# A change to a kernel

A Trainium2 kernel in raw Bass. Each change is traced through the code before it is run; then its result is given, and at the end why.

## The inputs

From the reference program:

~~~python
D_MODEL = 1024
BATCH = 1
SEQ = 512
DEPTH = 1
D_PLE = 256
HEAD_DIM = 64
ROPE_DIM = HEAD_DIM // 4
ROPE_THETA = 500000.0
N_HEADS_A = 8
N_HEADS_B = 8
WIDTH_A = N_HEADS_A * HEAD_DIM
WIDTH_B = N_HEADS_B * HEAD_DIM
N_IDX_HEADS = 8
IDX_DIM = 64
TOPK_MAX = 256
Q_BLOCK = 128
EPS = 1e-6
NEG = -1e30
SPLITS = (WIDTH_A, HEAD_DIM, HEAD_DIM, WIDTH_A,
          N_IDX_HEADS * IDX_DIM, IDX_DIM, N_IDX_HEADS,
          WIDTH_B, WIDTH_B, WIDTH_B, N_HEADS_B, WIDTH_B)
D_IN = sum(SPLITS)
DEPTH_2 = 2
GRID_W = 64
CTX_LEN = 256
D_MIX = D_MODEL
BRANCH_W = D_MIX // 2
A_HEADS = 8
A_QK = BRANCH_W // (2 * A_HEADS)
A_V = 2 * A_QK
CONV_W = 3
C_HEADS = 8
C_HEAD_DIM = BRANCH_W // C_HEADS
NA_KH = 8
NA_KW = 16
D_GROUPS = 8
D_GROUP_W = BRANCH_W // D_GROUPS
ROPE_BASE = 10000.0
N_EVEN = (DEPTH_2 + 1) // 2
N_ODD = DEPTH_2 // 2
EVEN_IN = 8 * BRANCH_W
ODD_IN = 6 * BRANCH_W
_drawn_inputs = setup_inputs
def setup_inputs(seed=0):
    out = dict(first_inputs(seed))
    for name, value in second_inputs(seed + 1).items():
        if name != "x":
            out[name + "_2"] = value
    return out
def setup_inputs(seed=0):
    import zlib
    import numpy as np
    out = dict(_drawn_inputs(seed))
    spreads = {}
    factors = {'g_post': 13.034,
     'g_ple': 17.108,
     'lam_a_2': 64.0,
     'subln_a_2': 34.301,
     'rpb_c_2': 38.17,
     'b_mod_2': 7.485,
     'norm_pre_2': 2.787,
     'norm_post_2': 3.896}
    for name, (base, spread) in spreads.items():
        noise = np.random.default_rng([zlib.crc32(name.encode()), seed]).standard_normal(out[name].shape)
        drawn = base * np.exp(spread * noise) if base else spread * noise
        out[name] = __import__('jax').numpy.asarray(drawn.astype(out[name].dtype))
    for name, factor in factors.items():
        out[name] = (out[name] * factor).astype(out[name].dtype)
    return out
~~~

## The kernel

This version passes the check below. Parts that the changes do not touch are left out, as marked.

~~~python
from contextlib import ExitStack
import numpy as np
import concourse.bass as bass
from concourse import mybir
F32 = mybir.dt.float32
F32R = mybir.dt.float32r
ALU = mybir.AluOpType
ACT = mybir.ActivationFunctionType
AX = mybir.AxisListType
P = 128
S = 512
L = 256
D = 1024
NK = D // P
ST = S // P
LT = L // P
HEADS = 8
TOPK = S // 4
EPS = 1e-6
NEG = -1e30
TAKEN = -3e38
IDX_SCALE = HEADS ** -0.5 * 64 ** -0.5
LAM_INIT = 0.8 - 0.6
ROOM = 4
STREAM = (
# ... lines 26 to 33 left out
MODS = [(l, i) for l in range(2) for i in range(6)]
HOSTS = ("ga", "gb", "ma0", "ma1", "mb0", "mb1", "wo0", "wo1", "pg0", "pg1", "gn", "ud")
GUEST = {host: mod for host, mod in zip(HOSTS, MODS)}
UNITS = {}
# ... lines 38 to 40 left out
    UNITS[_name] = list(range(_n, _n + _step * _k, _step))
# ... lines 42 to 44 left out
N_UNITS = _n
N_GRANULES = N_UNITS // 4
COL = {}
# ... lines 48 to 53 left out
N_COLS = _c
SQ = {n: i for i, n in enumerate(("ident", "causal", "perm_a", "perm_e", "ones_blk", "dft_c", "dft_s"))}
# ... lines 56 to 59 left out
    def swap(partner):
        m = np.zeros((P, P))
        m[partner, i] = 1.0
        return m
# ... lines 64 to 90 left out
def lay_out(a):
# ... lines 92 to 121 left out
    def put(name, v):
        v = np.asarray(v)
        cols[:v.shape[0], COL[name][0]:COL[name][1]] = v
# ... lines 125 to 132 left out
    put("subln", np.tile(np.asarray(a["subln_a_2"][0]), 2)[:, None])
# ... lines 134 to 158 left out
class Attention:
    def __init__(self, tiles, keys, maps, wide):
        self.tiles, self.keys, self.maps, self.wide = tiles, keys, maps, wide
        self.duos = [(pair, t) for pair in range(HEADS // 2) for t in range(tiles)]
        self.steps = 2 * len(self.duos)
    def tile(self, i):
        return self.duos[i // 2][1]
    def next_preps(self, i):
        pair, at = divmod(i, 2 * self.tiles)
        at -= 2 * self.tiles - 2 if self.maps == 2 else 2
        return (pair + 1, at) if at in (0, 1) and pair + 1 < HEADS // 2 else None
def build(nc, dram, out):
    with ExitStack() as ctx:
        def sb(name, shape, dt=F32):
            return ctx.enter_context(nc.sbuf_tensor(name, shape, dt))
        def sem(name):
            return ctx.enter_context(nc.semaphore(name))
        XH, XL = (sb(n, [P, NK, S], F32R) for n in ("x_high", "x_low"))
        CH, CL = (sb(n, [P, NK, L], F32R) for n in ("ctx_high", "ctx_low"))
        BH, BL = (sb(n, [P, 4, S], F32R) for n in ("b_high", "b_low"))
        KH, KL = (sb(n, [P, 4, S + L], F32R) for n in ("k_high", "k_low"))
        QM = sb("q_masked", [P, 4, 2, S], F32R)
        CT = sb("decay", [HEADS, 2, S], F32R)
        MASKR = sb("mask_r", [P, 2, P], F32R)
        WH, WL = (sb(n, [P, ROOM, 512], F32R) for n in ("w_high", "w_low"))
        RAW = sb("w_raw", [P, 2, 4, 512])
        MX = sb("mod_x", [P, NK, 4], F32R)
        SQC = sb("squares_sb", [P, len(SQ), P])
        TAB = sb("tables_sb", [P, 2, S])
        COLS = sb("cols_sb", [P, N_COLS])
        SEL = sb("sel_sb", [4, 2 + 2 * P])
        SM = sb("small", [P, 96])
        MC = sb("mod_cols", [P, 2, 16, 2])
        MROW, GROW = (sb(n, [4, 2, 512]) for n in ("mod_rows", "gate_rows"))
        LAM = sb("lam_sb", [P, 4 * 32])
        AR_COLS = 12352
        AR = sb("arena", [P, AR_COLS])
        CHA, CLA = (t[:, :, :].rearrange("p (a two) n -> p a (two n)", two=2) for t in (CH, CL))
        def arena(at, *shape):
            n = int(np.prod(shape))
            assert at + n <= AR_COLS, (at, shape)
            v = AR[:, at:at + n]
            if len(shape) == 2:
                v = v.rearrange("p (a b) -> p a b", a=shape[0])
            if len(shape) == 3:
                v = v.rearrange("p (a b c) -> p a b c", a=shape[0], b=shape[1])
            return v
        PS = ctx.enter_context(nc.psum_tensor("psum", [P, 8 * 512], F32))
        BANK = [PS[:, 512 * b:512 * b + 512] for b in range(8)]
        square = lambda name: SQC[:, SQ[name], :]
        col = lambda name, k=0: COLS[:, COL[name][0] + k:COL[name][0] + k + 1]
# ... lines 210 to 212 left out
        raw_in = [sem(f"raw_in{s}") for s in range(2)]
        w_hi, w_lo, w_used = sem("w_hi"), sem("w_lo"), sem("w_used")
        named = {}
        def sig(name):
            if name not in named:
                named[name] = sem(name)
            return named[name]
        def tile_in(t):
            return sig(f"x_in{t}" if t < ST else f"ctx_in{t - ST}")
        before, begun = {}, {}
        def stage(kind, name, n):
            if (kind, name) not in begun:
                begun[kind, name] = before.get(kind, 0)
                before[kind] = begun[kind, name] + n
            return sig(kind), begun[kind, name]
        fills, count, turn = {}, [0] * 8, [0]
        unit_done = {}
        def filled(eng, key):
            b, n = fills[key]
            eng.wait_ge(bank_full[b], n + 1)
            return BANK[b]
        def consumed(eng, key):
            b, n = fills[key]
            eng.wait_ge(bank_free[b], n + 1)
        def frees(ins, key):
            ins.then_inc(bank_free[fills[key][0]], 1)
        block = ctx.enter_context(nc.Block())
        def unit_ring_free(eng, u):
            if u >= ROOM:
                eng.wait_ge(*unit_done[u - ROOM])
        feat = [("f", j, P * j, P * j + P) for j in range(4)]
        tok = [("t", t, 0, 512) for t in range(ST)]
        featc = [("fc", j, L * j, L * j + L) for j in range(2)]
        tokc = [("tc", t, 0, 512) for t in range(LT)]
        SPEC = {"keys": [("f", 0, 0, P), ("f", 1, P, 2 * P)] + [("t", t, 256, 328) for t in range(ST)]
# ... lines 248 to 253 left out
        ATT = {
# ... lines 255 to 257 left out
            "dc": Attention(tiles=LT, keys=lambda t: L, maps=2, wide=L),
            "n": Attention(tiles=ST, keys=lambda t: S + L, maps=1, wide=S + L),
        }
        PREPS = {}
        n = 0
        for name, a in (("i", None), *ATT.items()):
            PREPS[name] = n
            n += HEADS * (a.maps if a else 1)
        def prep_of(name, head, m=0):
            maps = 1 if name == "i" else ATT[name].maps
            return PREPS[name] + head * maps + m
        slot_of = lambda prep: prep % 4
        def score_bank(a, i, m):
            if a.maps == 1:
                return i % 4 if a.wide <= 512 else 2 * (i % 2)
            return 2 * m if a.wide > 512 else 2 * (i % 2) + m
        A_X = arena(0, ST, D)
        A_JUNK = arena(4096, D)
        A_MASK = arena(0, 1280)
        A_QA = arena(1280, 4, S)
        A_QB = arena(3328, 4, S)
        A_VB = arena(5376, 4, S)
        A_VW = arena(7424, 4, 72)
        A_WI = arena(7712, 4, 8)
        A_QI = arena(7744, 4, S)
        A_SCW = arena(7744, 3, S)
        A_SC = arena(9792, 3, S)
        A_R = arena(11328, 2, S)
        A_KF = arena(3328, 2, S)
        A_F = arena(5376, 3, S)
        A_P = arena(7744, 4, S)
        A_PT = arena(9792, 4, 512)
        mask_at = lambda t: 64 * t * (t + 1)
        ROPE_A = ([(A_KF[:, i, :], ("keys", i)) for i in range(2)]
                  + [(q[:, j, :], (c, j)) for c, q in (("qi", A_QI), ("qa", A_QA)) for j in range(4)])
        def pt_at(name, d, hh, c0, w):
            places = A_PT if name in "ab" else N_PT if name == "n" else E_PT
            return places[:, 2 * (d % 2) + hh, c0:c0 + w]
        A_G = arena(8192, 4, S)
        M_MG = arena(0, 16, S)
        M_O = arena(0, ST, D)
        M_X = arena(4096, ST, D)
        M_PIN = arena(8192, ST, 256)
        M_TMP = arena(8192, 2, S)
        M_GPOST = arena(9216 + 1024, D)
        M_GPLE = arena(10240 + 1024, D)
        M_JUNK = QM[:, 0, :, :].rearrange("p a n -> p (a n)")
        G_TC = TAB[:, :, :]
        G_XN = arena(0, ST, D)
        G_CX = arena(9216, LT, D)
        G_X3N = [arena(c, D) for c in (3072, 4096, 5120, 0)]
        rows_of = lambda tiles: [tiles[:, t, :] for t in range(tiles.shape[1])]
        G_T = arena(8192, 4, S)
        E_QT = arena(0, 4, S)
        E_QC = arena(2048, 4, L)
        E_QCP = arena(2048, 2, S)
        E_V = arena(3072, LT + ST, 512)
        E_KF = arena(6144, 4, S)
        E_R = arena(8192, 2, S)
        E_P = arena(6144, 4, S + L)
        E_PT = arena(9216, 4, S + L)
        E_SQ = arena(6144, 6, S)
        E_RS = arena(3072, 6, S)
        E_G = arena(9216, 4, S)
        E_Z, E_ZC = arena(3072, 4, S), arena(5120, 4, L)
        E_Y, E_YC = arena(6144, 4, S), arena(8192, 4, L)
        E_ZCP, E_YCP = arena(5120, 2, S), arena(8192, 2, S)
        pair = lambda t: t.rearrange("p (a n) -> p a n", a=2)
        E_ROW = arena(3072, 2, D)
        E_BROW, E_NROW = arena(9216, D), arena(10240, D)
        E_O = arena(6144, ST + LT, D)
        E_X = arena(0, 3, D)
        ROPE_E = [(E_QT[:, j, :], ("e_q", j)) for j in range(4)] + [(E_KF[:, j, :], ("e_k", j)) for j in range(4)]
        N_QT = arena(0, 4, S)
        N_V = arena(2048, ST + LT, 512)
        N_B = arena(5120, 2, 14 * 64)
        N_P = arena(6912, 3, S + L)
        N_PT = arena(9216, 4, S + L)
        N_GD = arena(2048, 4, S)
        N_F = arena(4096, 8, S)
        N_Y = arena(8192, 4, S)
        N_G = arena(10240, 4, S)
        N_ROW = arena(2048, D)
        N_BROW, N_NROW = arena(4096, D), arena(5120, D)
        N_O = arena(8192, ST, D)
        N_X = arena(3072, 3, D)
        gate_row = lambda layer, i: (MROW if layer else GROW)[:, i % 2, :]
        PAIR_BIAS = lambda h: N_B[:, h % 2, :]
        qm_last = {}
        IDENT_R, CAUSAL_R = MASKR[:, 0, :], MASKR[:, 1, :]
        @block.tensor
        def _(pe):
            def open_bank(key, b):
                fills[key] = (b, count[b])
                if count[b]:
                    pe.wait_ge(bank_free[b], count[b])
                if b in tied:
                    pe.wait_ge(*tied.pop(b))
                count[b] += 1
                return BANK[b]
            def open_two(key, b):
                open_bank(key, b)
                if count[b + 1]:
                    pe.wait_ge(bank_free[b + 1], count[b + 1])
                tied[b + 1] = (bank_free[b], count[b])
                return PS[:, 512 * b:512 * b + 1024]
            def next_bank(key):
                turn[0] += 1
                return open_bank(key, (turn[0] - 1) % 8)
            def fills_bank(mm, key):
                mm.then_inc(bank_full[fills[key][0]], 1)
            used, tied = [0], {}
            by_k = lambda hi, lo, n: [(hi[:, k, :], lo[:, k, :]) for k in range(n)]
            X, C, B, CA, MXS = (by_k(*p) for p in ((XH, XL, NK), (CH, CL, NK), (BH, BL, 4), (CHA, CLA, 4), (MX, MX, NK)))
            split = lambda name: lambda k: pe.wait_ge(sig(name), k + 1)
            turned = lambda name: lambda k: consumed(pe, (name, k))
            due = []
            def unit(chunk, k, x, c=None):
                units, spec = UNITS[chunk], SPEC[chunk]
                u = units[k]
                pe.wait_ge(w_hi, u + 1)
                pe.wait_ge(w_lo, u + 1)
                wh, wl = WH[:, u % ROOM, :], WL[:, u % ROOM, :]
                for i, (kind, j, a, b) in enumerate(spec):
# ... lines 382 to 413 left out
            def turn_due():
                while due:
                    layer, i = due.pop()
                    consumed(pe, (f"mod{layer}_{i}", 0))
                    acc = next_bank(("modT", layer, i))
                    for j in range(4):
                        mm = pe.matmul(acc[:, 2 * j:2 * j + 2], MROW[:, i % 2, P * j:P * j + P], SEL[:, 0:2],
                                       start=True, stop=True)
                    fills_bank(mm, ("modT", layer, i))
            def gemm(chunk, x, c=None, ready=None):
                n = len(UNITS[chunk])
                for k in range(n):
                    if ready:
                        ready(k)
                    unit(chunk, k, x, c)
                    if chunk in GUEST:
                        unit("mod%d_%d" % GUEST[chunk], k, MXS)
                    if k == min(3, n - 2):
                        turn_due()
                if chunk in GUEST and GUEST[chunk][1] < 4:
                    due.append(GUEST[chunk])
            def turns(name, tiles, src, n_k):
                for k in range(n_k):
                    acc = next_bank((name, k))
                    for t in range(tiles):
                        mm = pe.transpose(acc[:, P * t:P * t + P], src[t][:, P * k:P * k + P], ident)
                    fills_bank(mm, (name, k))
            def turn_pairs(name, src):
                for p in range(NK // 2):
                    acc = next_bank((name, p))
                    for k in range(2):
                        for t in range(LT):
                            c = L * k + P * t
                            mm = pe.transpose(acc[:, c:c + P], src[:, t, P * (2 * p + k):P * (2 * p + k) + P], ident)
                    fills_bank(mm, (name, p))
            def rotate(name, tiles, perm):
                for i, (q, src) in enumerate(tiles):
                    consumed(pe, src)
                    acc = next_bank((name, i))
                    fills_bank(pe.matmul(acc[:, :], square(perm), q, start=True, stop=True), (name, i))
            def scores(key, bank, prep, t, kh, kl, extra=()):
                pe.wait_ge(sig("qm"), prep + 1)
                qh, ql = (QM[:, slot_of(prep), n, P * t:P * t + P] for n in range(2))
                n_keys = kh.shape[-1]
                acc = (open_bank if n_keys <= 512 else open_two)(key, bank)
                for c0 in range(0, n_keys, 512):
                    part = slice(c0, min(c0 + 512, n_keys))
                    passes = [(qh, kh[:, part], c0), (ql, kh[:, part], c0), (qh, kl[:, part], c0), *extra]
                    for n, (l, r, c) in enumerate(passes):
                        mm = pe.matmul(acc[:, c:c + r.shape[-1]], l, r, start=n == 0, stop=n == len(passes) - 1)
                fills_bank(mm, key)
                qm_last[prep] = key
            def attention(name, keys_of, v_of, p_of, pt_of, extra=lambda head, t, w: ()):
                a = ATT[name]
                lead = 1 if a.maps * a.wide > 1024 else 2
                def score(i, m):
                    if i < a.steps:
                        (pr, t), hh = a.duos[i // 2], i % 2
                        scores((name, "S", i, m), score_bank(a, i, m), prep_of(name, 2 * pr + hh, m), t,
                               *keys_of(pr, a.keys(t)), extra=extra(2 * pr + hh, t, a.keys(t)))
                def turn(i):
                    if i < 0:
                        return
                    n = a.keys(a.tile(i)) // P
                    pe.wait_ge(sig(f"{name}_p"), i + 1)
                    for c in range(0, n, 4):
                        key = (name, "T", i, c)
                        acc = open_bank(key, 4 + (i % 2 if a.wide <= 512 else c // 4))
                        for kt in range(c, min(n, c + 4)):
                            mm = pe.transpose(acc[:, P * (kt - c):P * (kt - c) + P],
                                              p_of(i)[:, P * kt:P * kt + P], ident)
                        fills_bank(mm, key)
# ... lines 486 to 550 left out
            pe.wait_ge(sig("mask_r"), 2)
            def decay(head, t, w):
                one = MASKR[0:HEADS, 0, head:head + 1].broadcast_to((HEADS, P))
                return ((one, CT[:, 0, 0:w], 0), (one, CT[:, 1, 0:w], 0), (IDENT_R, CAUSAL_R, P * t))
# ... lines 555 to 580 left out
            def gate_rows(layer):
                for i in (4, 5):
                    consumed(pe, (f"mod{layer}_{i}", 0))
                    for v in range(2 - layer):
                        key = ("modG", layer, i, v)
                        acc = next_bank(key)
                        fills_bank(pe.matmul(acc[:, :], SEL[:, 2 + P * v:2 + P * v + P], gate_row(layer, i),
                                             start=True, stop=True), key)
# ... lines 589 to 637 left out
                    consumed(pe, (f"dft{i}", j))
                acc = next_bank(("fmix", j))
                pe.matmul(acc[:, :], square("dft_c"), N_F[:, j, :], start=True, stop=False)
                fills_bank(pe.matmul(acc[:, :], square("dft_s"), N_F[:, 4 + j, :], start=False, stop=True),
                           ("fmix", j))
            gate_rows(1)
            mixed = [(KH[:, k, 0:S], KL[:, k, 0:S]) for k in range(4)] + X[4:]
            gemm("oo0", mixed, ready=split("nix_lo"))
            gemm("oo1", mixed)
        @block.gpsimd
        def _(pool):
            for u in range(N_UNITS):
                g = u // 4
                if u % 4 == 0:
                    pool.wait_ge(raw_in[g % 2], 16 * (g // 2 + 1))
                pool.wait_ge(w_hi, u + 1)
                pool.tensor_tensor(WL[:, u % ROOM, :], RAW[:, g % 2, u % 4, :],
                                   WH[:, u % ROOM, :].bitcast(F32), ALU.subtract).then_inc(w_lo, 1)
        @block.sync
        def _(sp):
            for t in range(ST):
                sp.dma_start(A_X[:, t, :], dram["x"][P * t:P * t + P, :]).then_inc(sig(f"x_in{t}"), 16)
            sp.dma_start(SQC[:, :, :], dram["squares"].rearrange("a p n -> p a n")).then_inc(sig("consts_in"), 16)
            sp.dma_start(COLS[:, :], dram["cols"]).then_inc(sig("consts_in"), 16)
            sp.dma_start(TAB[:, :, :], dram["tables"][0:2].rearrange("a p n -> p a n")).then_inc(sig("consts_in"), 16)
            sp.dma_start(SEL[:, :], dram["sel"]).then_inc(sig("consts_in"), 16)
            sp.dma_start(LAM[:, :], dram["lam"].broadcast_to((P, P))).then_inc(sig("consts_in"), 16)
            for g in range(N_GRANULES):
                if g >= 2:
                    sp.wait_ge(w_hi, 4 * (g - 1))
                    sp.wait_ge(w_lo, 4 * (g - 1))
                sp.dma_start(RAW[:, g % 2, :, :].rearrange("p a n -> p (a n)"),
                             dram["stream"][g]).then_inc(raw_in[g % 2], 16)
        SSQ, NEGMAX, ROWSUM, RINV, TOP8 = 0, 16, 24, 32, 40
        scr = lambda c, n=1: SM[:, c:c + n]
        @block.scalar
        def _(act):
            at = [0]
            def high(upto):
                while at[0] <= min(upto, N_UNITS - 1):
                    u = at[0]
                    if u % 4 == 0:
                        act.wait_ge(raw_in[(u // 4) % 2], 16 * (u // 8 + 1))
                    if u >= ROOM:
                        act.wait_ge(*unit_done[u - ROOM])
                    act.copy(WH[:, u % ROOM, :], RAW[:, (u // 4) % 2, u % 4, :]).then_inc(w_hi, 1)
                    at[0] += 1
            def ahead(chunk):
                high(UNITS[chunk][-1] + ROOM - 1)
            def link(ins):
                n = act_step[0] = act_step[0] + 1
                ins.then_inc(sig("act_step"), 1)
                act.wait_ge(sig("act_step"), n)
            act_step = [0]
            def rms(name, n, src, ready, junk, c=SSQ, width=D, each=False):
                squares_summed, b = stage("squares_summed", name, n)
                for t in range(n):
# ... lines 695 to 709 left out
            def guest_rows(host):
# ... lines 711 to 721 left out
                frees(act.copy(row, ps[0:4, :]), key)
            def prep(name, head, m, q, mask, width=S):
                p = prep_of(name, head, m)
                if p >= 4:
                    filled(act, qm_last[p - 4])
                act.activation(QM[:, slot_of(p), 0, 0:width], q, ACT.Copy, scale=mask).then_inc(sig("qm_hi"), 1)
            def x_ready(t):
                act.wait_ge(sig(f"x_in{t}"), 16)
                if t == ST - 1:
                    act.wait_ge(sig("consts_in"), 16 * 5)
# ... lines 732 to 735 left out
            for k in range(NK):
                ps = filled(act, ("xT", k))
                act.activation(XH[:, k, :], ps[:, :], ACT.Copy, scale=col("g_pre", k)).then_inc(sig("xT_hi"), 1)
            ahead("keys")
            for i in range(2):
# ... lines 741 to 748 left out
            act.wait_ge(sig("f_sum"), 1)
            act.copy(CT[:, 0, :], A_F[0:HEADS, 1, :]).then_inc(sig("ct_hi"), 1)
            for c, q, scale in (("qi", A_QI, 1.0), ("qa", A_QA, -0.125)):
                ahead(c)
# ... lines 753 to 758 left out
            def prep_i(h):
                act.wait_ge(sig("rope_a_out"), 3 + h // 2)
                prep("i", h, 0, A_QI[:, h // 2, :], col("mask2", h % 2))
# ... lines 762 to 784 left out
            def softmax(name, exps, prep_head, out):
                a = ATT[name]
                for hh in range(2):
                    prep_head(0, hh)
                for m in range(a.maps):
                    exps(0, 0, m)
                for i in range(a.steps):
                    if i + 1 < a.steps:
                        exps(i + 1, a.tile(i + 1), 0)
                    if i:
                        turned_out(name, i - 1)
                    if i + 1 < a.steps:
                        if a.maps == 2:
                            exps(i + 1, a.tile(i + 1), 1)
                        if a.next_preps(i + 1):
                            prep_head(*a.next_preps(i + 1))
                    if i % 2 and i >= 5:
                        values_out(name, (i - 5) // 2, out)
                turned_out(name, a.steps - 1)
                for d in range(len(a.duos) - 2, len(a.duos)):
                    values_out(name, d, out)
            def turned_out(name, i):
                a = ATT[name]
                d, hh = i // 2, i % 2
                if a.wide <= 512 and hh == 1:
                    return
                if d >= 2:
                    filled(act, (name, "O", d - 2))
                key, w = (name, "T", i, 0), min(a.keys(a.tile(i)), 512)
                ps = filled(act, key)
                frees(act.copy(pt_at(name, d, hh, 0, w), ps[:, 0:w]), key)
            def values_out(name, d, out):
                key = (name, "O", d)
                ps = filled(act, key)
                frees(act.copy(out(*ATT[name].duos[d]), ps[:, 0:P]), key)
# ... lines 820 to 823 left out
            def exps_a(i, t, m):
                consumed(act, ("a", "S", i, 0))
                w = P * (t + 1)
                act.activation(A_P[:, i % 4, 0:w], A_P[:, i % 4, 0:w], ACT.Exp, bias=scr(NEGMAX + i % 4), scale=-1.0,
                               accum_out=scr(ROWSUM + i % 4)).then_inc(sig("a_exp"), 1)
            def exps_b(i, t, m):
                act.wait_ge(sig("b_neg"), i + 1)
                w = P * (t + 1)
                if i >= 4:
                    filled(act, ("b", "T", i - 4, 0))
                key = ("b", "S", i, 0)
                ps = BANK[fills[key][0]]
                frees(act.activation(A_P[:, i % 4, 0:w], ps[:, 0:w], ACT.Exp, bias=scr(NEGMAX + i % 4),
                                     accum_out=scr(ROWSUM + i % 4)), key)
            def preps_a(pr, hh):
                act.wait_ge(sig("rope_a_out"), 7 + pr)
                prep("a", 2 * pr + hh, 0, A_QA[:, pr, :], col("mask2", hh))
            def preps_b(pr, hh):
                consumed(act, ("qb", pr))
                prep("b", 2 * pr + hh, 0, A_QB[:, pr, :], col("mask2", hh))
# ... lines 844 to 887 left out
            def o_ready(t):
                consumed(act, ("wo0", t))
                consumed(act, ("wo1", t))
# ... lines 891 to 906 left out
            def affine_pairs(name):
                for p in range(NK // 2):
                    consumed(act, (name, p))
                    act.copy(CH[:, 2 * p:2 * p + 2, :], pair(G_TC[:, p % 2, :])).then_inc(sig(f"{name}_hi"), 1)
# ... lines 911 to 922 left out
            def affine_split(name):
                for k in range(NK):
                    consumed(act, (name, k))
                    act.copy(XH[:, k, :], G_T[:, k % 4, :]).then_inc(sig(f"{name}_hi"), 1)
# ... lines 927 to 952 left out
            def exps_two(name):
                def f(i, t, m):
                    w, key, c = ATT[name].keys(t), (name, "S", i, m), 2 * (i % 4) + m
                    if i >= 2 and m == 0:
                        filled(act, (name, "T", i - 2, 4 if w > 512 else 0))
                    act.wait_ge(sig(f"{name}_neg"), 2 * i + m + 1)
                    b = fills[key][0]
                    frees(act.activation(E_P[:, 2 * (i % 2) + m, 0:w], PS[:, 512 * b:512 * b + w], ACT.Exp,
                                         bias=scr(NEGMAX + c), accum_out=scr(ROWSUM + c)), key)
                return f
            def preps_two(name, q, width, ready):
                def f(pr, hh):
                    ready(pr)
                    for m in range(2):
                        prep(name, 2 * pr + hh, m, q[:, pr, :], col("mask4", 2 * hh + m), width)
                return f
# ... lines 969 to 975 left out
            def gates(chunk, name, n, g, done_before):
                ahead(chunk)
                for i in range(n):
                    ps = filled(act, (chunk, i))
                    if i >= 4:
                        act.wait_ge(sig(name), i - 3)
                    elif done_before is not None:
                        act.wait_ge(sig(done_before[0]), done_before[1] - 3 + i)
                    act.activation(g[:, i % 4, :], ps[:, :], ACT.Sigmoid).then_inc(sig(f"{name}_sig"), 1)
            gates("e_ga", "e_ga_g", 6, E_G, None)
            def high_mixed(gated, x_tiles, c_pairs):
                for p in range(2):
                    act.wait_ge(sig(gated), 5 + p)
                    for hi, q in (x_tiles[2 * p], x_tiles[2 * p + 1], c_pairs[p]):
                        act.copy(hi, q).then_inc(sig("mix_hi"), 1)
# ... lines 991 to 1017 left out
            def e_ready(t):
                consumed(act, ("eo0", t))
                consumed(act, ("eo1", t))
            rms("eo", ST + LT, lambda t: E_O[:, t, :], e_ready, M_JUNK, c=0)
            def x3_ready(t):
                act.wait_ge(sig("x3"), t + 1)
                if t < ST:
                    act.dma_start(dram["x3"][P * t:P * t + P, :], E_O[:, t, :]).then_inc(sig("x3_out"), 16)
                n = t + 3
                if n < ST + LT:
                    src = dram["x2"][P * n:P * n + P, :] if n < ST else dram["ctx"][P * (n - ST):P * (n - ST) + P, :]
                    act.dma_start(E_X[:, n % 3, :], src).then_inc(tile_in(n), 16)
# ... lines 1030 to 1049 left out
            def exps_n(i, t, m):
                hh = i % 2
                p, c, key = N_P[:, i % 3, :], 2 * (i % 4), ("n", "S", i, 0)
                act.wait_ge(sig("n_neg"), i + 1)
                b = fills[key][0]
                act.activation(p[:, 0:S], p[:, 0:S], ACT.Exp, bias=scr(NEGMAX + c),
                               accum_out=scr(ROWSUM + c)).then_inc(sig("n_exp"), 1)
                frees(act.activation(p[:, S:], PS[:, 512 * (b + 1):512 * (b + 1) + L], ACT.Exp, bias=scr(NEGMAX + c),
                                     accum_out=scr(ROWSUM + c + 1)), key)
                if t == ST - 1 and i // (2 * ST) + 1 < HEADS // 2:
                    h = 2 * (i // (2 * ST)) + hh
                    act.dma_start(PAIR_BIAS(h), dram["bias"][h + 2]).then_inc(sig(f"bias_in{hh}"), 16)
            def preps_n(pr, hh):
                consumed(act, ("n_q", pr))
                prep("n", 2 * pr + hh, 0, N_QT[:, pr, :], col("mask2", hh))
# ... lines 1065 to 1067 left out
            for j in range(4):
                act.wait_ge(sig("gn_g"), j + 1)
                act.copy(KH[:, j, 0:S], N_QT[:, j, :]).then_inc(sig("nix_hi"), 1)
            ahead("ud")
            for t in range(ST):
# ... lines 1073 to 1087 left out
            act.wait_ge(sig("nix_lo"), 8)
            act.dma_start(N_BROW, dram["rows"][5:6, :].broadcast_to((P, D))).then_inc(sig("gate_rows1_in"), 16)
            act.dma_start(N_NROW, dram["rows"][3:4, :].broadcast_to((P, D))).then_inc(sig("gate_rows1_in"), 16)
            act.wait_ge(sig("row1"), 2)
            for t in range(3):
                act.dma_start(N_X[:, t, :], dram["x3"][P * t:P * t + P, :]).then_inc(sig(f"x_in{t}"), 16)
            act.dma_start(N_QT[:, 0:2, :].rearrange("p a n -> p (a n)"), dram["x3"][P * 3:P * 4, :]).then_inc(sig("x_in3"), 16)
            ahead("oo0")
            for t in range(ST):
# ... lines 1097 to 1099 left out
            def n_ready(t):
                consumed(act, ("oo0", t))
                consumed(act, ("oo1", t))
# ... lines 1103 to 1108 left out
        def _(dve):
            dve_step = [0]
            def link(ins):
                dve_step[0] += 1
                ins.then_inc(sig("dve_step"), 1)
                dve.wait_ge(sig("dve_step"), dve_step[0])
            def root_of(name, n, t, c=SSQ):
                root_made, b = stage("root_made", name, n)
                dve.wait_ge(root_made, b + t + 1)
                link(dve.reciprocal(scr(c + t), scr(c + t)))
            def rms(name, n, c=SSQ, width=D):
                root_made, b = stage("root_made", name, 1)
                dve.wait_ge(root_made, b + 1)
                link(dve.reciprocal(scr(c, n), scr(c, n)))
            weighed = [0]
            def weigh(name, n, tile, gain):
                squares_summed, b = stage("squares_summed", name, n)
                for t in range(n):
                    dve.wait_ge(squares_summed, b + t + 1)
                    dve.tensor_tensor(tile(t), tile(t), gain(t), ALU.mult).then_inc(sig("weighed"), 1)
                weighed[0] += n
            def add_normed(t, o, x, out, name, c=SSQ):
                if t == 0:
                    dve.wait_ge(sig("weighed"), weighed[0])
                dve.scalar_tensor_tensor(out, o, scr(c + t), x, ALU.mult, ALU.add).then_inc(sig(name), 1)
            def prep(name, head, m, q, mask, width=S):
                p = prep_of(name, head, m)
                dve.wait_ge(sig("qm_hi"), p + 1)
                qm = QM[:, slot_of(p), :, 0:width]
                dve.scalar_tensor_tensor(qm[:, 1, :], q, mask, qm[:, 0, :].bitcast(F32), ALU.mult,
                                         ALU.subtract).then_inc(sig("qm"), 1)
            def low(out, x, hi, hi_name, n):
                dve.wait_ge(sig(hi_name), n)
                return dve.tensor_tensor(out, x, hi.bitcast(F32), ALU.subtract)
# ... lines 1143 to 1166 left out
            link(dve.scalar_tensor_tensor(Z, Z, 0.0, W1, ALU.min, ALU.subtract))
            dve.tensor_tensor_scan(W1, W2, Z, 0.0, ALU.mult, ALU.subtract).then_inc(sig("f_sum"), 1)
            dve.wait_ge(sig("ct_hi"), 1)
            dve.tensor_tensor(CT[:, 1, :], W1, CT[:, 0, :].bitcast(F32), ALU.subtract).then_inc(sig("ct_lo"), 1)
            dve.wait_ge(sig("consts_in"), 16 * 5)
            def rope(name, i, q, r, width=S):
                link(dve.tensor_tensor(r[:, 0, :], q, TAB[:, 0, :], ALU.mult))
                ps = filled(dve, (name, i))
                frees(dve.tensor_tensor(r[:, 1, :], ps[:, :], TAB[:, 1, :], ALU.mult), (name, i))
                consumed(dve, (name, i))
                dve.tensor_tensor(q, r[:, 0, :], r[:, 1, :], ALU.add).then_inc(sig(f"{name}_out"), 1)
# ... lines 1178 to 1190 left out
            def prep_i(h):
                dve.wait_ge(sig("rope_a_out"), 3 + h // 2)
                prep("i", h, 0, A_QI[:, h // 2, :], col("mask2", h % 2))
# ... lines 1194 to 1208 left out
            def turn_of(t, ins):
                dve_step[0] += 1
                ins.then_inc(sig("dve_step"), 1)
                last[t] = dve_step[0]
            def tile_ready(t):
                dve.wait_ge(sig("dve_step"), last[t])
            dve.wait_ge(sig("idx_sum"), 3 * HEADS)
            link(dve.tensor_scalar(A_MASK[:, 0:P], square("causal"), -1.0, None, ALU.mult))
            tiles = [(t, P * (t + 1), A_SC[:, t - 1, 0:P * (t + 1)], A_SCW[:, t - 1, 0:P * (t + 1)],
# ... lines 1218 to 1225 left out
                    tile_ready(t)
                    turn_of(t, dve.match_replace(work, best, work if n else sc, TAKEN))
                if n == TOPK // 16:
                    for j in range(4):
                        ps = filled(dve, ("kb", j))
                        frees(low(KL[:, j, 0:S], ps[:, :], KH[:, j, 0:S], "kb_hi", j + 1), ("kb", j))
            for t, w, sc, work, best in tiles:
                tile_ready(t)
                link(dve.tensor_scalar(A_MASK[:, mask_at(t):mask_at(t) + w], work, TAKEN / 2, -NEG, ALU.is_gt, ALU.mult))
            def softmax(name, maxima, norm, prep_head):
                a = ATT[name]
                for hh in range(2):
                    prep_head(0, hh)
                for m in range(a.maps):
                    maxima(0, 0, m)
                for i in range(a.steps):
                    if i + 1 < a.steps:
                        maxima(i + 1, a.tile(i + 1), 0)
                    norm(i, a.tile(i))
                    if i + 1 < a.steps and a.maps == 2:
                        maxima(i + 1, a.tile(i + 1), 1)
                    if i:
                        turned_out(name, i - 1)
                    if a.next_preps(i + 1):
                        prep_head(*a.next_preps(i + 1))
                turned_out(name, a.steps - 1)
            def turned_out(name, i):
                a = ATT[name]
                d, hh, n = i // 2, i % 2, a.keys(a.tile(i))
                if a.wide <= 512 and hh == 0:
                    return
                if d >= 2:
                    filled(dve, (name, "O", d - 2))
                c = 512 if a.wide > 512 else 0
                key = (name, "T", i, c // P)
                ps = filled(dve, key)
                frees(dve.tensor_copy(pt_at(name, d, hh, c, n - c), ps[:, 0:n - c]), key)
            def max_a(i, t, m):
                key, w, p = ("a", "S", i, 0), P * (t + 1), A_P[:, i % 4, :]
                ps = filled(dve, key)
                if i >= 4:
                    filled(dve, ("a", "T", i - 4, 0))
                frees(dve.tensor_tensor_reduce(p[:, 0:w], ps[:, 0:w], A_MASK[:, mask_at(t):mask_at(t) + w], 1.0,
                                               -3 * NEG, ALU.add, ALU.min, scr(NEGMAX + i % 4)), key)
            def max_b(i, t, m):
                ps = filled(dve, ("b", "S", i, 0))
                dve.tensor_reduce(scr(NEGMAX + i % 4), ps[:, 0:P * (t + 1)], AX.X, ALU.max, negate=True)\
                   .then_inc(sig("b_neg"), 1)
            def norm(name):
                def f(i, t):
                    if name == "a":
                        dve.wait_ge(sig("a_exp"), i + 1)
                    else:
                        consumed(dve, (name, "S", i, 0))
                    p = A_P[:, i % 4, 0:P * (t + 1)]
                    link(dve.reciprocal(scr(RINV + i % 4), scr(ROWSUM + i % 4)))
                    dve.tensor_scalar(p, p, scr(RINV + i % 4), None, ALU.mult).then_inc(sig(f"{name}_p"), 1)
                return f
            def preps_of(name, q):
                def f(pr, hh):
                    prep(name, 2 * pr + hh, 0, q[:, pr, :], col("mask2", hh))
                return f
            for v, name in enumerate(("c", "c_ctx")):
                a, b = COL[name]
                sv = scr(64 + 8 * v, 8)
                dve.wait_ge(sig("c_sig"), v + 1)
                link(dve.tensor_tensor(sv, sv, COLS[:, a:b], ALU.mult))
                link(dve.tensor_copy(MX[:, :, 2 * v], sv))
                dve.tensor_tensor(MX[:, :, 2 * v + 1], sv, MX[:, :, 2 * v].bitcast(F32), ALU.subtract)\
                   .then_inc(sig("mx"), 1)
            dve.wait_ge(sig("consts_in"), 16 * 5)
# ... lines 1297 to 1318 left out
                            consumed(dve, key)
                            dve.tensor_tensor(row(v)[:, part], row(v)[:, part], nrow[:, part], ALU.mult)\
                               .then_inc(sig(f"row{layer}"), 1)
                if 3 in parts:
                    for i in (2, 3):
                        consumed(dve, ("modT", layer, i))
                    a, b = COL[f"npre{layer}"]
                    link(dve.scalar_tensor_tensor(MC[:, layer, 8:16, :], MC[:, layer, 8:16, :], 1.0,
                                                  COLS[:, a:b].unsqueeze(2).broadcast_to((P, 8, 2)), ALU.add, ALU.mult))
            softmax("a", max_a, norm("a"), preps_of("a", A_QA))
            softmax("b", max_b, norm("b"), preps_of("b", A_QB))
            for c, name, q, hi, lo in (("ga", "oa", A_QA, CHA, CLA), ("gb", "ob", A_QB, BH, BL)):
                for d in range(len(ATT[name[1]].duos)):
                    consumed(dve, (name[1], "O", d))
                for j in range(4):
                    dve.wait_ge(sig(f"{c}_sig"), j + 1)
                    frees(dve.tensor_tensor(A_G[:, j, :], A_G[:, j, :], BANK[fills[(c, j)][0]][:, :], ALU.mult), (c, j))
                    consumed(dve, (c, j))
                    dve.tensor_tensor(q[:, j, :], q[:, j, :], A_G[:, j, :], ALU.mult).then_inc(sig(f"{name}_g"), 1)
                for j in range(4):
# ... lines 1339 to 1376 left out
                def low_part(p):
                    t = slice(2 * p, 2 * p + 2)
                    low(CL[:, t, :], pair(G_TC[:, p % 2, :]), CH[:, t, :], f"{name}_hi", p + 1)\
                        .then_inc(sig(f"{name}_lo"), 1)
# ... lines 1381 to 1404 left out
            def normed_out(name, n, tiles, n_x, signal, place, c=SSQ):
                def one(t):
                    root_of(name, n, t, c)
                    dve.tensor_scalar(place(t), tiles(t), scr(c + t), None, ALU.mult)\
                       .then_inc(sig(signal if t < n_x else "c3n"), 1)
                return one
# ... lines 1411 to 1416 left out
            def affine_split(name, layer):
                def low_part(k):
                    low(XL[:, k, :], G_T[:, k % 4, :], XH[:, k, :], f"{name}_hi", k + 1).then_inc(sig(f"{name}_lo"), 1)
                for k in range(NK):
                    ps = filled(dve, (name, k))
                    if k >= 4:
                        dve.wait_ge(sig(f"{name}_lo"), k - 3)
                    frees(dve.tensor_scalar(G_T[:, k % 4, :], ps[:, :], MC[:, layer, 8 + k, 0:1], MC[:, layer, k, 0:1],
                                            ALU.mult, ALU.add), (name, k))
                    if k:
                        low_part(k - 1)
                low_part(NK - 1)
# ... lines 1429 to 1444 left out
                frees(dve.tensor_copy(E_V[:, t, :], ps[:, :]), ("e_v", ST + t))
            dve.wait_ge(sig("ke_lo"), 4)
            def max_two(name):
                def f(i, t, m):
                    key, w = (name, "S", i, m), ATT[name].keys(t)
                    filled(dve, key)
                    b = fills[key][0]
                    dve.tensor_reduce(scr(NEGMAX + 2 * (i % 4) + m), PS[:, 512 * b:512 * b + w], AX.X, ALU.max,
                                      negate=True).then_inc(sig(f"{name}_neg"), 1)
                return f
            def norm_two(name):
                def f(i, t):
                    w = ATT[name].keys(t)
                    for m in range(2):
                        consumed(dve, (name, "S", i, m))
                    c = 2 * (i % 4)
                    e = [E_P[:, 2 * (i % 2) + m, 0:w] for m in range(2)]
                    link(dve.reciprocal(scr(RINV + c, 2), scr(ROWSUM + c, 2)))
                    link(dve.tensor_scalar(e[1], e[1], scr(RINV + c + 1), scr(82), ALU.mult, ALU.mult))
                    dve.scalar_tensor_tensor(e[0], e[0], scr(RINV + c), e[1], ALU.mult, ALU.add)\
                       .then_inc(sig(f"{name}_p"), 1)
                return f
            def preps_two(name, q, width):
                def f(pr, hh):
                    for m in range(2):
                        prep(name, 2 * pr + hh, m, q[:, pr, :], col("mask4", 2 * hh + m), width)
                return f
            softmax("d", max_two("d"), norm_two("d"), preps_two("d", E_QT, S))
            softmax("dc", max_two("dc"), norm_two("dc"), preps_two("dc", E_QC, L))
            values = [E_QT[:, j, :] for j in range(4)] + [E_QCP[:, p, :] for p in range(2)]
            for name in ("d", "dc"):
                for d in range(len(ATT[name].duos)):
                    consumed(dve, (name, "O", d))
            for i, v in enumerate(values):
                dve.tensor_tensor(E_SQ[:, i, :], v, v, ALU.mult).then_inc(sig("sq"), 1)
            for i, v in enumerate(values):
                consumed(dve, ("ms", i))
                r = E_RS[:, i, :]
                link(dve.reciprocal(r, r))
                dve.scalar_tensor_tensor(v, v, scr(83), r, ALU.mult, ALU.mult).then_inc(sig("subln"), 1)
            dve.wait_ge(sig("subln"), 6)
            def gates(chunk, name, tiles, g):
                for i, q in enumerate(tiles):
                    dve.wait_ge(sig(f"{name}_sig"), i + 1)
                    gt, ps = g[:, i % 4, :], filled(dve, (chunk, i))
                    frees(dve.tensor_tensor(gt, gt, ps[:, :], ALU.mult), (chunk, i))
                    consumed(dve, (chunk, i))
                    dve.tensor_tensor(q, q, gt, ALU.mult).then_inc(sig(name), 1)
            def low_mixed(x_tiles, c_pairs, before):
                for p in range(2):
                    for n, (hi, lo, q) in enumerate((x_tiles[2 * p], x_tiles[2 * p + 1], c_pairs[p])):
                        low(lo, q, hi, "mix_hi", before + 3 * p + n + 1).then_inc(sig("mix_lo"), 1)
# ... lines 1497 to 1547 left out
            for t in range(LT):
                ps = filled(dve, ("n_v", ST + t))
                frees(dve.tensor_copy(N_V[:, ST + t, :], ps[:, :]), ("n_v", ST + t))
            def max_n(i, t, m):
                hh, pr, c = i % 2, i // (2 * ST), NEGMAX + 2 * (i % 4)
                key, p = ("n", "S", i, 0), N_P[:, i % 3, :]
# ... lines 1554 to 1562 left out
                dve.tensor_scalar(scr(c), scr(c), scr(c + 1), -1.0, ALU.max, ALU.mult).then_inc(sig("n_neg"), 1)
            def norm_n(i, t):
                consumed(dve, ("n", "S", i, 0))
                dve.wait_ge(sig("n_exp"), i + 1)
                c = 2 * (i % 4)
                link(dve.tensor_tensor(scr(RINV + c), scr(ROWSUM + c), scr(ROWSUM + c + 1), ALU.add))
                link(dve.reciprocal(scr(RINV + c), scr(RINV + c)))
                p = N_P[:, i % 3, :]
                dve.tensor_scalar(p, p, scr(RINV + c), None, ALU.mult).then_inc(sig("n_p"), 1)
            softmax("n", max_n, norm_n, preps_of("n", N_QT))
            for d in range(len(ATT["n"].duos)):
                consumed(dve, ("n", "O", d))
            gates("gn", "gn_g", [N_QT[:, j, :] for j in range(4)], N_G)
            for j in range(4):
                low(KL[:, j, 0:S], N_QT[:, j, :], KH[:, j, 0:S], "nix_hi", j + 1).then_inc(sig("nix_lo"), 1)
            for t in range(ST):
                ps = filled(dve, ("ud", t))
                frees(low(BL[:, t, :], ps[:, :], BH[:, t, :], "ud_hi", t + 1), ("ud", t))
            for i in range(4):
# ... lines 1582 to 1603 left out
INPUTS = ("stream", "x", "ctx", "p", "cols", "rows", "squares", "tables", "sel", "lam", "bias")
def kernel(**inputs):
    import concourse.bacc as bacc
    from concourse.bass_utils import run_bass_kernel_spmd
    nc = bacc.Bacc("TRN2", target_bir_lowering=False, num_devices=1)
    arrays = lay_out(inputs)
    dram = {n: nc.dram_tensor(n, arrays[n].shape, F32, kind="ExternalInput").ap() for n in INPUTS}
    for n in ("x2", "x3"):
        dram[n] = nc.dram_tensor(n + "_kept", (S, D), F32, kind="Internal").ap()
    out = nc.dram_tensor("out", (S, D), F32, kind="ExternalOutput").ap()
    build(nc, dram, out)
    r = run_bass_kernel_spmd(nc, [{n: arrays[n] for n in INPUTS}], core_ids=[0])
    return r.results[0]["out"].reshape(1, S, D)
~~~

## The check

Each version is built for the chip and then run in the instruction-level simulator with its race detector on. The run must end, and the outputs must be finite and agree with the reference within bounds. A version can fail by a data race, a semaphore race, a deadlock, NaN or inf, wrong values, a read of memory that it has not written, or a refusal by the build. The simulator fills memory that was never written with NaN and refuses most reads of bytes that still belong to an earlier tile.

## Change 1, to the kernel above

~~~diff
--- before.py
+++ after.py
@@ -226,6 +226,7 @@
                 before[kind] = begun[kind, name] + n
             return sig(kind), begun[kind, name]
         fills, count, turn = {}, [0] * 8, [0]
+        globals()["FILLS"] = fills
         unit_done = {}
         def filled(eng, key):
             b, n = fills[key]
@@ -644,15 +645,35 @@
             mixed = [(KH[:, k, 0:S], KL[:, k, 0:S]) for k in range(4)] + X[4:]
             gemm("oo0", mixed, ready=split("nix_lo"))
             gemm("oo1", mixed)
+        QUERIES = {"a": A_QA, "b": A_QB, "d": E_QT, "dc": E_QC, "n": N_QT}
         @block.gpsimd
         def _(pool):
-            for u in range(N_UNITS):
-                g = u // 4
-                if u % 4 == 0:
-                    pool.wait_ge(raw_in[g % 2], 16 * (g // 2 + 1))
-                pool.wait_ge(w_hi, u + 1)
-                pool.tensor_tensor(WL[:, u % ROOM, :], RAW[:, g % 2, u % 4, :],
-                                   WH[:, u % ROOM, :].bitcast(F32), ALU.subtract).then_inc(w_lo, 1)
+            def low_weights(first, last):
+                for u in range(first, last + 1):
+                    g = u // 4
+                    if u % 4 == 0:
+                        pool.wait_ge(raw_in[g % 2], 16 * (g // 2 + 1))
+                    pool.wait_ge(w_hi, u + 1)
+                    pool.tensor_tensor(WL[:, u % ROOM, :], RAW[:, g % 2, u % 4, :],
+                                       WH[:, u % ROOM, :].bitcast(F32), ALU.subtract).then_inc(w_lo, 1)
+            def low_queries(name):
+                for head in range(HEADS):
+                    for m in range(ATT[name].maps):
+                        p = prep_of(name, head, m)
+                        q = QUERIES[name][:, head // 2, :]
+                        mask = col("mask2", head % 2) if ATT[name].maps == 1 else col("mask4", 2 * (head % 2) + m)
+                        pool.wait_ge(sig("qm_hi"), p + 1)
+                        qm = QM[:, slot_of(p), :, 0:q.shape[-1]]
+                        pool.scalar_tensor_tensor(qm[:, 1, :], q, mask, qm[:, 0, :].bitcast(F32), ALU.mult,
+                                                  ALU.subtract).then_inc(sig("qm"), 1)
+            at = 0
+            for chunk, names in (("vb", "a b"), ("e_v", "d dc"), ("n_v", "n")):
+                last = UNITS[chunk][-1] + ROOM - 1
+                low_weights(at, last)
+                at = last + 1
+                for name in names.split():
+                    low_queries(name)
+            low_weights(at, N_UNITS - 1)
         @block.sync
         def _(sp):
             for t in range(ST):
@@ -1232,10 +1253,8 @@
             for t, w, sc, work, best in tiles:
                 tile_ready(t)
                 link(dve.tensor_scalar(A_MASK[:, mask_at(t):mask_at(t) + w], work, TAKEN / 2, -NEG, ALU.is_gt, ALU.mult))
-            def softmax(name, maxima, norm, prep_head):
+            def softmax(name, maxima, norm):
                 a = ATT[name]
-                for hh in range(2):
-                    prep_head(0, hh)
                 for m in range(a.maps):
                     maxima(0, 0, m)
                 for i in range(a.steps):
@@ -1246,8 +1265,6 @@
                         maxima(i + 1, a.tile(i + 1), 1)
                     if i:
                         turned_out(name, i - 1)
-                    if a.next_preps(i + 1):
-                        prep_head(*a.next_preps(i + 1))
                 turned_out(name, a.steps - 1)
             def turned_out(name, i):
                 a = ATT[name]
@@ -1280,10 +1297,6 @@
                     p = A_P[:, i % 4, 0:P * (t + 1)]
                     link(dve.reciprocal(scr(RINV + i % 4), scr(ROWSUM + i % 4)))
                     dve.tensor_scalar(p, p, scr(RINV + i % 4), None, ALU.mult).then_inc(sig(f"{name}_p"), 1)
-                return f
-            def preps_of(name, q):
-                def f(pr, hh):
-                    prep(name, 2 * pr + hh, 0, q[:, pr, :], col("mask2", hh))
                 return f
             for v, name in enumerate(("c", "c_ctx")):
                 a, b = COL[name]
@@ -1325,8 +1338,8 @@
                     a, b = COL[f"npre{layer}"]
                     link(dve.scalar_tensor_tensor(MC[:, layer, 8:16, :], MC[:, layer, 8:16, :], 1.0,
                                                   COLS[:, a:b].unsqueeze(2).broadcast_to((P, 8, 2)), ALU.add, ALU.mult))
-            softmax("a", max_a, norm("a"), preps_of("a", A_QA))
-            softmax("b", max_b, norm("b"), preps_of("b", A_QB))
+            softmax("a", max_a, norm("a"))
+            softmax("b", max_b, norm("b"))
             for c, name, q, hi, lo in (("ga", "oa", A_QA, CHA, CLA), ("gb", "ob", A_QB, BH, BL)):
                 for d in range(len(ATT[name[1]].duos)):
                     consumed(dve, (name[1], "O", d))
@@ -1464,13 +1477,8 @@
                     dve.scalar_tensor_tensor(e[0], e[0], scr(RINV + c), e[1], ALU.mult, ALU.add)\
                        .then_inc(sig(f"{name}_p"), 1)
                 return f
-            def preps_two(name, q, width):
-                def f(pr, hh):
-                    for m in range(2):
-                        prep(name, 2 * pr + hh, m, q[:, pr, :], col("mask4", 2 * hh + m), width)
-                return f
-            softmax("d", max_two("d"), norm_two("d"), preps_two("d", E_QT, S))
-            softmax("dc", max_two("dc"), norm_two("dc"), preps_two("dc", E_QC, L))
+            softmax("d", max_two("d"), norm_two("d"))
+            softmax("dc", max_two("dc"), norm_two("dc"))
             values = [E_QT[:, j, :] for j in range(4)] + [E_QCP[:, p, :] for p in range(2)]
             for name in ("d", "dc"):
                 for d in range(len(ATT[name].duos)):
@@ -1569,7 +1577,7 @@
                 link(dve.reciprocal(scr(RINV + c), scr(RINV + c)))
                 p = N_P[:, i % 3, :]
                 dve.tensor_scalar(p, p, scr(RINV + c), None, ALU.mult).then_inc(sig("n_p"), 1)
-            softmax("n", max_n, norm_n, preps_of("n", N_QT))
+            softmax("n", max_n, norm_n)
             for d in range(len(ATT["n"].duos)):
                 consumed(dve, ("n", "O", d))
             gates("gn", "gn_g", [N_QT[:, j, :] for j in range(4)], N_G)
~~~

### Trace

1. The hunks, in order.
   - `globals()["FILLS"] = fills` stores a dict reference in the module and touches no device state.
   - The Pool block now has `low_weights(first, last)` (RAW, WH, WL, `raw_in`, `w_hi`, `w_lo`) and `low_queries(name)` (QM low halves, A_QA, A_QB, E_QT, E_QC, N_QT, COLS, `qm_hi`, `qm`). A driver alternates the two around chunks `vb`, `e_v` and `n_v`.
   - The Vector `softmax` loses its first `prep_head` calls, its later ones and the parameter.
   - `preps_of` and the Vector `preps_two` are deleted, and the five `softmax` calls are shortened. The Vector `prep` and `prep_i` stay for name `"i"`.

2. Names at trace time. `QUERIES` is built in `build` after the arena views exist. `ATT`, `prep_of`, `slot_of`, `col` and `SM` views do not depend on block order. Pool never reads `fills`. The Scalar block keeps its own `preps_a`, `preps_b`, `preps_two` and `preps_n`, so the deleted Vector names are not theirs. On the Vector side, all five printed calls pass three arguments. Nothing is left undefined in the printed lines.

3. Prep numbering. PREPS gives i=0, a=8, b=16, d=24, dc=40, n=56, and the end is 64. Pool walks head 0..7, then m: a gives 8..15, b 16..23, d 24..39, dc 40..55, n 56..63. The Scalar engine issues heads 0 and 1, then `(pair+1, 0)` and `(pair+1, 1)`, with both m inside each head. For `a` (tiles=4, maps=1), `next_preps(i)` fires at i%8 = 2 and 3, giving heads 2,3, then 4,5, then 6,7. For `d` it fires at i%8 = 6 and 7. For `dc` (tiles=2), i%4 = 2 and 3. In each case the Scalar order equals p order, so `wait_ge(qm_hi, p + 1)` names exactly the prep Pool needs.

4. Same operands as the removed code? First trip: p=8, `A_QA[:, 0, :]`, `mask2` column 0, slot 0, width 512. Middle: p=24+2*3+1=31, head 3, m=1, `E_QT[:, 1, :]`, `mask4` column 2*1+1=3, slot 3. For `dc`, `E_QC` is arena(2048, 4, 256), so `q.shape[-1]` is 256, which is the old width L. Last: p=63, `N_QT[:, 3, :]`, `mask2` column 1, slot 3. These match the Scalar high halves, and the arithmetic is unchanged: q*mask minus the rounded high half.

5. Is the instruction legal on Pool? All operands are in SBUF: QM output, arena query, COLS `[P,1]` scalar and QM high half. The PSUM ban on GpSimd in the Trainium skill's PSUM page therefore does not apply. Pool already writes an F32R output from F32 inputs with `tensor_tensor` and `ALU.subtract` into WL. The Trainium skill does not say outright whether `scalar_tensor_tensor` with a pointer scalar is accepted on Pool. It is an elementwise op of the same nature as the one already used, and this remains a small build risk.

6. Does Pool read each q after it is written? It waits only on `qm_hi`. For `a` the Scalar engine first does `wait_ge(sig("rope_a_out"), 7 + pr)`. For `b` it does `consumed(act, ("qb", pr))`, and for `n` `consumed(act, ("n_q", pr))`. For `d` and `dc` it calls `ready(pr)`, whose body is left out, but the Scalar activation reads the very same q before its increment. Producer to Scalar to `qm_hi` to Pool is a chain of completions. COLS is covered too, because the Scalar engine waited for `consts_in` 80 in `x_ready`.

7. Who overwrites q while Pool may be reading? `values_out` writes attention results into the query tile. With d=(pr, t), it waits for `(name, "O", d)`. PE's values for that duo need both heads' scores at tile t, and those wait `qm >= prep + 1` for both heads (and both maps). Those increments come from Pool instructions that read `q[:, pr]`. So Pool's read, `qm`, PE, bank_full and the Scalar write are in order. The PE values code is partly left out, but its input is the softmax of those scores. Later Vector gating waits for every `O`.

8. QM slot reuse. For p=12 (slot 0), the Scalar engine waits `filled(act, qm_last[8])`, the last score that read prep 8. PE is in order, so both halves of slot 0 are free. `qm_hi` then reaches 13 and Pool writes the low half. At the handover, p=8 follows `qm_last[4]`, and that score waited `qm >= 5`, which covers the Vector low half of prep 4. M_JUNK overlays slot 0 with Scalar `rms` writes. They come after attention results that depend on Pool's `qm`, and before the Scalar engine's next `qm_hi`. That chain also holds.

9. Semaphore `qm` now has two incrementing engines. Could Pool's ninth increment land before the Vector's eighth and satisfy `wait_ge(qm, 8)` early? Pool's p=8 needs Scalar `qm_hi` 9. By `qm_last[4]` alone only `qm >= 5` is proven. The rest depends on what the Scalar engine waits for between `prep_i(7)` and `prep("a", 0)`, in lines partly left out (762 to 784, 820 to 823, 844 to 887). What is visible does not settle it. The `kb` banks are drained by the Vector engine only inside the top-k loop, after `wait_ge(sig("idx_sum"), 3 * HEADS)`, which follows all eight index heads' scores. The `b` keys need that. The index scores are also placed in small banks whose rectified results pass through A_R before the softmax region A_P, which shares arena columns 7744 and up with A_QI. Overwriting A_QI requires the index preps to be finished. The eight Vector increments likely precede, but the closing Scalar wait is unseen. Within Pool, increments 9 to 64 come from one engine.

10. Can the in-order Pool queue deadlock? During `low_queries("a")` and `("b")`, Pool supplies no weights past `UNITS["vb"][-1] + 3`. The Scalar `ahead(chunk)` runs `high(UNITS[chunk][-1] + ROOM - 1)`, the same bound. With `last` as vb's final unit, the Scalar engine can reach last+3 because `unit_done[last]` needs weights only through last, all of which Pool has made. The loader needs `w_lo >= 4(g-1)`. For g=(last+3)//4 this is at most last-1 units, already produced.

11. Does PE need a unit beyond last+3 before attention b ends? The Vector order is `softmax("a")`, `softmax("b")`, then the `ga`/`gb` gating, and a gate bank is freed only there. `d` and `dc` are adjacent as well, followed by `subln` and the gates. `n` is followed by `gn`. The Vector lines before `d` copy `e_v` and those before `n` copy `n_v`, agreeing with these chunks being last. STREAM and the PE sequence are left out, so the exact adjacency cannot be shown. The opposite wait, Pool stuck on weights before `low_queries`, needs Scalar and PE projection work among other work, none of which needs the queries that Pool has still to make.

12. Waits lost with the Vector preps. The removed `wait_ge(sig("qm_hi"), p + 1)` protected only the operands of the deleted Vector preps. Vector maxima wait with `filled`, norms with `consumed` or `a_exp`, and copies wait on T and O banks. In `max_a`, overwriting A_P slot i%4 still waits for `("a", "T", i - 4, 0)`. No remaining Vector line used the deleted wait to guard its operands.

13. Weighing. Pool's read of q and its write of the QM low half are the riskiest accesses. The `qm_hi` wait, backed by `filled(act, qm_last[p - 4])`, closes the write, and PE's `wait_ge(sig("qm"), prep + 1)` closes the later overwrite. Residual risks, in order, are a hang if a chunk sits between `vb` and attention b, a semaphore race at the 8-to-9 handover, and a refusal of the Pool instruction. None is shown by a printed line, so the forecast is a pass.

Verdict before the run: it passes the check (chance of passing: 80 in 100).

### Result

The version was refused by the build.

~~~text
ValueError: I-9812: Engine Pool is invalid for TensorScalarPtr instruction. Must be DVE. A scalar_tensor_tensor runs only on the Vector engine (DVE), and the compiler refuses the program. Use nc.vector.scalar_tensor_tensor
  line 1622, in kernel: build(nc, dram, out)
  line 649, in build: @block.gpsimd
  line 675, in _: low_queries(name)
  line 667, in low_queries: pool.scalar_tensor_tensor(qm[:, 1, :], q, mask, qm[:, 0, :].bitcast(F32), ALU.mult,
~~~

## Trying a fix

The build refuses a TensorScalarPtr instruction on engine Pool, saying that `scalar_tensor_tensor` runs only on the Vector engine. Lines 675 and 667 are the driver's `low_queries(name)` and the added `pool.scalar_tensor_tensor(...)`. The first refused call is `low_queries("a")`, p=8. Step 5 accepted it by analogy with the `tensor_tensor` of `low_weights` and left only a small risk. The opcode itself is barred, so all 56 calls from that one line share the fault.

The repair can form `q * mask - high` on Pool by `tensor_tensor` alone, with the mask broadcast. The product must stay F32 until the subtraction, or its low part is rounded away. A completion wait must separate the two instructions. Returning the work to Vector would undo the change.

~~~diff
--- before.py
+++ after.py
@@ -665,6 +665,10 @@
                         pool.wait_ge(sig("qm_hi"), p + 1)
                         qm = QM[:, slot_of(p), :, 0:q.shape[-1]]
-                        pool.scalar_tensor_tensor(qm[:, 1, :], q, mask, qm[:, 0, :].bitcast(F32), ALU.mult,
-                                                  ALU.subtract).then_inc(sig("qm"), 1)
+                        product = qm[:, 1, :].bitcast(F32)
+                        pool.tensor_tensor(product, q, mask.broadcast_to((P, q.shape[-1])),
+                                           ALU.mult).then_inc(sig("pool_step"), 1)
+                        pool.wait_ge(sig("pool_step"), p - PREPS["a"] + 1)
+                        pool.tensor_tensor(qm[:, 1, :], product, qm[:, 0, :].bitcast(F32),
+                                           ALU.subtract).then_inc(sig("qm"), 1)
             at = 0
             for chunk, names in (("vb", "a b"), ("e_v", "d dc"), ("n_v", "n")):
~~~

Both instructions are now Pool `tensor_tensor`, a form `low_weights` already uses. The F32 view keeps the product unrounded, and the second write gives PE its F32R low half. `pool_step` counts 1 to 56 as p goes 8 to 63, and `qm` still rises once per prep, after both operations. New risks are an F32 write into an F32R tile, the broadcast input and one more semaphore. The 8-to-9 handover and the queue order remain partly unseen, yet a pass is likelier. Chance of passing: 77 in 100.

The patched version was refused by the build.

~~~text
DOES NOT COMPILE: [INTERNAL_ERROR] [NCC_INLA001] Unhandled exception with message: === BIR verification failed ===
Reason: Instruction output is consumed by FP32r matmult I-550 but is not rounded to FP32r
Instruction: I-9812
Opcode: TensorTensor
Instruction Source: (TensorTensor: I-9812)Source Kernel "kernel:"File "kernel.py",line 668
Output index: 0
Argument AP:
Access Pattern: [[4096,128],[1,512]]
Offset: 512
Memory Location: {q_masked}@SB<0,106624>(128x16384)#Internal DebugInfo: <q_masked||[128, 4, 2, 512]>
[cut]
~~~

### A second try, on top of the first

The run shows that the first cause was right but its patch fell short. The `scalar_tensor_tensor` refusal is gone, and the verifier now refuses its replacement. Instruction I-9812 is the TensorTensor of line 668. Offset 512 with `[1,512]` in `q_masked` is slot 0, low half, the product of p=8. That write goes through `.bitcast(F32)`, and matmult I-550 demands rounding to FP32r. The message is cut after that.

Every write there must therefore be F32R, yet a rounded product would lose the low part. Subtracting first avoids this. With mask 1, `q - high` is the wanted low half. With mask 0, the later multiplication clears it. This rests on `mask2` and `mask4` holding only 0 and 1, which is likely but left out.

~~~diff
--- before.py
+++ after.py
@@ -665,10 +665,10 @@
                         pool.wait_ge(sig("qm_hi"), p + 1)
                         qm = QM[:, slot_of(p), :, 0:q.shape[-1]]
-                        product = qm[:, 1, :].bitcast(F32)
-                        pool.tensor_tensor(product, q, mask.broadcast_to((P, q.shape[-1])),
-                                           ALU.mult).then_inc(sig("pool_step"), 1)
+                        pool.tensor_tensor(qm[:, 1, :], q, qm[:, 0, :].bitcast(F32),
+                                           ALU.subtract).then_inc(sig("pool_step"), 1)
                         pool.wait_ge(sig("pool_step"), p - PREPS["a"] + 1)
-                        pool.tensor_tensor(qm[:, 1, :], product, qm[:, 0, :].bitcast(F32),
-                                           ALU.subtract).then_inc(sig("qm"), 1)
+                        pool.tensor_tensor(qm[:, 1, :], qm[:, 1, :].bitcast(F32),
+                                           mask.broadcast_to((P, q.shape[-1])),
+                                           ALU.mult).then_inc(sig("qm"), 1)
             at = 0
             for chunk, names in (("vb", "a b"), ("e_v", "d dc"), ("n_v", "n")):
~~~

Both Pool outputs are now typed F32R, as the WL write already is, so the quoted objection no longer applies. The difference is rounded once where the mask is 1, as before, and multiplying by 0 or 1 adds no error. No memory is added and the wait stays between the two instructions. A scale hidden in `mask4` would give wrong values. The queue order and the `qm` handover have still not been run, but a pass remains likelier. Chance of passing: 76 in 100.

The patched version passed the check.

The run confirms that the build accepts both `tensor_tensor` forms and that the outputs stay within bounds; the patched version was not run on a chip. The patch cures the fault and keeps all 56 preps on Pool. It gives up the fused operation: each prep takes two Pool instructions with a wait between them. The first try's demand that the product stay F32 until the subtraction holds only when the multiplication comes first; the patch that passed subtracts first and never forms that product. That the masks hold only 0 and 1 was a guess at left-out lines; a pass within bounds does not print their values.

## Why change 1 failed

The message refuses the instruction for its engine: a `scalar_tensor_tensor` runs only on the Vector engine. The passing kernel's `prep` issued it as `dve.scalar_tensor_tensor`, so the question never arose.

The first try ran into a second rule: the verifier wants an output that an FP32r matmul consumes to be rounded to FP32r. The fused instruction had kept its product inside and wrote only the F32R low half.

On a chip. The build refuses this version, so no program exists and nothing reaches a chip.

The trace in hindsight. Step 5 went wrong. It asked the right question of `pool.scalar_tensor_tensor(...)`, then closed it as "an elementwise op of the same nature as the one already used". The `tensor_tensor` that produces WL has no pointer scalar and one ALU op, so it proves nothing about an instruction with a per-partition scalar and two ops. In the printed kernel every `scalar_tensor_tensor` is a `dve.` call, while Pool issues only `tensor_tensor`. That was a warning, though not a proof; the rule itself belongs to the build. Step 13 then ranked this refusal last, behind a hang and a semaphore race that no printed line showed.

Step 10's count for the loader holds. With g = (last+3)//4, `wait_ge(w_lo, 4 * (g - 1))` needs 4(g-1) units, at most last-1 of them, and these end at unit last-2 or earlier. The step's reason for the Scalar engine is off by one: for u = last+3, `high` waits for `unit_done[u - ROOM]`, which is `unit_done[last - 1]` and not `unit_done[last]`. That wait also needs only weights that Pool has made, so the step's conclusion stands.

Step 9 named a possible race at the handover of `qm` from Vector to Pool. The patched version keeps that handover and the order of the Pool queue, and its run showed neither a race nor a hang.

To carry over. When a change moves an instruction to another engine, check that this exact instruction form is allowed there; a `tensor_tensor` already on Pool does not vouch for a `scalar_tensor_tensor`, which the build accepts only on the Vector engine. When the form is then split in two, check that the intermediate result may be written where it is put, in the dtype it is given.
